# Four-layer transformer with sparse, differential, latent and convolutional token mixing

A Trainium2 kernel in Tile, and a series of changes to it. Each change is traced through the code, then its result is given.

The kernel runs four layers over 256 tokens of width 1024, each a token mixer followed by a feed-forward part, with `x` kept in SBUF. Weights stream by DMA into `raw` tiles, and `load_split` cuts them into a high part `wh` and a low part `wl`, which `mm3` multiplies as three products into PSUM. The eight PSUM banks are shared out as three accumulators in `psA`, two transpose tiles in `psT`, two score tiles in `psS` and one tile `R` in `psR`. A generator, `ada_steps`, computes modulation vectors and is advanced a few steps at a time by `fill` among the matmuls, with `drain` finishing it. Semaphores are generated from tile dependencies, and a tile that finds no free slot of its tag waits until an earlier one has had its last access.

## The inputs

The reference program's inputs, by name, type and shape:

~~~text
x: float32 [1, 256, 1024]
c: float32 [1, 1024]
positions: int32 [1, 256]
ada_w: float32 [2, 1024, 6144]
ada_b: float32 [2, 6144]
attn_norm: float32 [2, 1024]
ffn_norm: float32 [2, 1024]
ffn_w_gate: float32 [2, 1024, 2816]
ffn_w_up: float32 [2, 1024, 2816]
ffn_w_down: float32 [2, 2816, 1024]
sp_w_in: float32 [1, 1024, 2840]
sp_w_out: float32 [1, 1024, 1024]
moba_q_norm: float32 [1, 64]
moba_k_norm: float32 [1, 64]
nsa_q_norm: float32 [1, 64]
nsa_k_norm: float32 [1, 3, 64]
nsa_cmp_pos: float32 [1, 2, 32, 64]
nsa_cmp_w1: float32 [1, 2, 32, 64, 256]
nsa_cmp_w2: float32 [1, 2, 256, 64]
diff_w_in: float32 [1, 1024, 3072]
diff_w_out: float32 [1, 1024, 1024]
diff_q_norm: float32 [1, 64]
diff_k_norm: float32 [1, 64]
diff_lambda: float32 [1, 4, 64]
diff_out_norm: float32 [1, 128]
c_2: float32 [1, 1024]
ctx_2: float32 [1, 256, 1024]
c_ctx_2: float32 [1024]
ada_w_2: float32 [2, 1024, 6144]
ada_b_2: float32 [2, 6144]
ln_g_2: float32 [2, 2, 1024]
ln_b_2: float32 [2, 2, 1024]
mix_in_w_2: float32 [1, 1024, 1056]
pool_w_2: float32 [1, 4, 128, 128]
pool_scale_2: float32 [1, 512]
q_norm_2: float32 [1, 256]
q_up_2: float32 [1, 256, 768]
kv_norm_2: float32 [1, 256]
kv_up_2: float32 [1, 256, 1024]
mix_out_w_2: float32 [1, 1024, 1024]
ffn_gate_2: float32 [1, 1024, 2816]
ffn_up_2: float32 [1, 1024, 2816]
ffn_down_2: float32 [1, 2816, 1024]
hy_in_w_2: float32 [1, 1024, 3072]
hy_conv_w_2: float32 [1, 3, 3072]
hy_conv_b_2: float32 [1, 3072]
hy_fw1_2: float32 [1, 33, 64]
hy_fb1_2: float32 [1, 64]
hy_fw2_2: float32 [1, 64, 64]
hy_fb2_2: float32 [1, 64]
hy_fw3_2: float32 [1, 64, 64]
hy_fb3_2: float32 [1, 64]
hy_fout_2: float32 [1, 64, 2048]
hy_freq_2: float32 [1, 64]
hy_skip_2: float32 [1, 1024]
hy_out_w_2: float32 [1, 1024, 1024]
router_w_2: float32 [1, 1024, 8]
moe_gate_2: float32 [1, 8, 1024, 3584]
moe_up_2: float32 [1, 8, 1024, 3584]
moe_down_2: float32 [1, 8, 3584, 1024]
~~~

## The kernel

This version passes the check below. Parts that the changes do not touch are left out, as marked.

~~~python
import math
from contextlib import ExitStack
import numpy as np
import concourse.bass as bass
import concourse.tile as tile
from concourse import mybir
F32 = mybir.dt.float32
F32R = mybir.dt.float32r
BF16 = mybir.dt.bfloat16
I32 = mybir.dt.int32
AF = mybir.ActivationFunctionType
OP = mybir.AluOpType
AX = mybir.AxisListType
PSUM = bass.MemoryType.PSUM
P = 128
S = 256
D = 1024
KT = D // P
FF = 2816
FE = 3584
NE = 8
FILL = 3
ALPHA = (2.0 * 2) ** 0.25
MSCALE = 96 ** -0.5
NEG = -float(2.0 ** 100)
SCALE = 0.125
EPS = 1e-6
LAM_INIT = 0.8 - 0.6 * float(np.exp(-0.3 * 1))
class Pack:
    def __init__(self):
        self.blocks, self.off = [], 0
    def add(self, parts):
        kc = len(parts[0][1]) // P
        n = sum(c1 - c0 for _, _, c0, c1 in parts)
        self.blocks.append((self.off, kc, n, parts))
        self.off += P * kc * n
        return len(self.blocks) - 1
# ... lines 38 to 52 left out
def pack_cols(m, k, chunks, rows=None):
    rows = rows or list(range(k))
    pk = Pack()
    for c0, c1 in chunks:
        kc = min(k // P, 2048 // (c1 - c0))
        for k0 in range(0, k // P, kc):
            kk = min(kc, k // P - k0)
            pk.add([(m, rows[k0 * P:(k0 + kk) * P], c0, c1)])
    return pk
def pack_wide(m, k, n, rows=None):
    rows = rows or list(range(k))
    pk = Pack()
    for k0 in range(0, k // P, 2):
        pk.add([(m, rows[k0 * P:(k0 + 2) * P], 0, n)])
    return pk
def pack_pair(g, u, k, f, step=256):
    pk = Pack()
    for c0 in range(0, f, step):
        for k0 in range(0, k // P, 4):
            r = list(range(k0 * P, (k0 + 4) * P))
            pk.add([(g, r, c0, c0 + step), (u, r, c0, c0 + step)])
    return pk
SP_CHUNKS = [(2048, 2560), (2560, 2840), (1536, 2048), (0, 512), (512, 1024), (1024, 1536)]
SP_ROWS = [512 + (a + 4 * s) * 64 + d for a in range(4) for s in range(2) for d in range(64)] + list(range(512))
C512 = lambda n: [(i, i + 512) for i in range(0, n, 512)]
PACKS = {
# ... lines 79 to 93 left out
COLS = ["c", "c2", "cctx", "an0", "an1", "fn0", "fn1", "moba_q", "moba_k", "nsa_q", "nsa_k0", "nsa_k1", "nsa_k2",
        "diff_q", "diff_k", "diff_o", "lg00", "lg01", "lg10", "lb00", "lb01", "lb10", "qnm", "kvnm", "pscale",
        "hw0", "hw1", "hw2", "hb", "hskip", "fb1", "fb2", "fb3", "freq"]
COLN = {n: 1 for n in COLS}
COLN.update({n: 8 for n in ("c", "c2", "cctx", "an0", "an1", "fn0", "fn1", "lg00", "lg01", "lg10", "lb00", "lb01", "lb10", "hskip")})
COLN.update({"qnm": 2, "kvnm": 2, "pscale": 4, "hw0": 24, "hw1": 24, "hw2": 24, "hb": 24})
COLO = {}
# ... lines 101 to 104 left out
NCOLS = _o
KINDS = ["moba_q", "moba_k", "nsa_q", "nsa_k0", "nsa_k1", "nsa_k2", "diff_q", "diff_k"]
# ... lines 107 to 196 left out
def body(ctx, tc, A, out, stop=None, start=0):
    nc = tc.nc
    V, SC, G, T = nc.vector, nc.scalar, nc.gpsimd, nc.tensor
    pool = lambda n, b, **k: ctx.enter_context(tc.tile_pool(name=n, bufs=b, **k))
    cst = pool("cst", 1)
    xp = pool("xp", 1)
    xT = pool("xT", 1)
    rawp = pool("raw", 4)
    splp = pool("spl", 3)
    adap = pool("adap", 2)
    gatep = pool("gatep", 3)
    tmp = pool("tmp", 2)
    sm = pool("sm", 2)
    psA = pool("psA", 3, space=PSUM)
    psT = pool("psT", 2, space=PSUM)
    psS = pool("psS", 2, space=PSUM)
    psR = pool("psR", 1, space=PSUM)
    acc_t = lambda: psA.tile([P, 512], F32, name="acc")
    tr_t = lambda: psT.tile([P, 512], F32, name="tr")
    sc_t = lambda: psS.tile([P, 512], F32, name="sc")
    cols = cst.tile([P, NCOLS], F32, name="cols")
    nc.sync.dma_start(cols, A["cols"])
    C = lambda n: cols[:, COLO[n]:COLO[n] + COLN[n]]
    x = xp.tile([P, 2, D], F32, name="x")
    nc.sync.dma_start(x, A["x"].rearrange("(t p) d -> p t d", p=P))
    jp = cst.tile([P, P], I32, name="jp")
    G.iota(jp, pattern=[[1, P]], base=0, channel_multiplier=-1)
    ident = cst.tile([P, P], F32, name="ident")
    V.tensor_scalar(ident, jp, 0.0, None, op0=OP.is_equal)
    identb = cst.tile([P, P], BF16, name="identb")
    V.tensor_copy(identb, ident)
    maskb = cst.tile([P, P], BF16, name="maskb")
    V.tensor_scalar(maskb, jp, 0.0, NEG, op0=OP.is_gt, op1=OP.mult)
    pj = cst.tile([P, 4], I32, name="pj")
    G.iota(pj, pattern=[[-32, 4]], base=0, channel_multiplier=1)
    pjf = cst.tile([P, 4], F32, name="pjf")
    V.tensor_scalar(pjf, pj, 0.0, None, op0=OP.is_equal)
    sel4 = cst.tile([P, 32], F32, name="sel4")
    V.tensor_tensor(sel4, ident[:, 0:32], ident[:, 32:64], op=OP.add)
    V.tensor_tensor(sel4, sel4, ident[:, 64:96], op=OP.add)
    V.tensor_tensor(sel4, sel4, ident[:, 96:128], op=OP.add)
    def rsqrt(v, n):
        y = sm.tile([P, n], F32, name="rsq_y", tag=f"rsq_y{n}")
        t = sm.tile([P, n], F32, name="rsq_t", tag=f"rsq_t{n}")
        V.tensor_scalar(y.bitcast(I32), v.bitcast(I32), 1, None, op0=OP.logical_shift_right)
        V.tensor_scalar(y.bitcast(I32), y.bitcast(I32), -1, 0x5F3759DF, op0=OP.mult, op1=OP.add)
        for _ in range(3):
            V.tensor_tensor(t, y, y, op=OP.mult)
            V.tensor_tensor(t, t, v, op=OP.mult)
            V.tensor_scalar(t, t, -0.5, 1.5, op0=OP.mult, op1=OP.add)
            V.tensor_tensor(y, y, t, op=OP.mult)
        return y
    def load_split(flat, blk):
        off, kc, n, _ = blk
        w = rawp.tile([P, 2048], F32, name="raw")
        nc.sync.dma_start(w[:, :kc * n], flat[off:off + P * kc * n].rearrange("(p x) -> p x", p=P))
        per = max(1, min(kc, 1024 // n))
        res = []
        for k0 in range(0, kc, per):
            m = min(per, kc - k0) * n
            ws = w[:, k0 * n:k0 * n + m]
            h = splp.tile([P, 1024], F32R, name="wh")
            SC.activation(h[:, :m], ws, AF.Copy)
            l = splp.tile([P, 1024], F32R, name="wl")
            V.tensor_tensor(l[:, :m], ws, h[:, :m].bitcast(F32), op=OP.subtract)
            for k in range(m // n):
                res.append((h[:, k * n:(k + 1) * n], l[:, k * n:(k + 1) * n]))
        return res
    def mm3(acc, xh, xl, h, l, start, stop):
        T.matmul(acc, xh, h, start=start, stop=False)
        T.matmul(acc, xl, h, start=False, stop=False)
        T.matmul(acc, xh, l, start=False, stop=stop)
    tsl = lambda t: slice(t * P, (t + 1) * P)
    def acc4():
        return [[acc_t(), acc_t()], [acc_t(), sc_t()]]
    def linear(xh, xl, flat, pk, b0, nk, two=None):
        n = pk.blocks[b0][2]
        accs = [acc_t(), (two or acc_t)()]
        k = 0
        while k < nk:
            blk = pk.blocks[b0]
            for h, l in load_split(flat, blk):
                for t in range(2):
                    mm3(accs[t][:, :n], xh[:, k, tsl(t)], xl[:, k, tsl(t)], h, l, k == 0, k == nk - 1)
                k += 1
            b0 += 1
        fill(FILL)
        return accs, b0
    def linear_wide(xh, xl, flat, pk, nk):
        accs = acc4()
        k = 0
        for blk in pk.blocks:
            for h, l in load_split(flat, blk):
                for t in range(2):
                    for n in range(2):
                        ns = slice(n * 512, (n + 1) * 512)
                        mm3(accs[t][n], xh[:, k, tsl(t)], xl[:, k, tsl(t)], h[:, ns], l[:, ns], k == 0, k == nk - 1)
                k += 1
            fill(FILL)
        return accs
    def ada_steps(w, b, rep, modT, gates, pieces, ctxT=None):
        for q in pieces:
            R = psR.tile([P, 512], F32, name="R")
            for k in range(KT):
                t = adap.tile([P, 1024], F32, name="adaw")
                nc.sync.dma_start(t, w[k * P:(k + 1) * P, q * D:(q + 1) * D])
                for j in range(4):
                    T.matmul(R[32 * j:32 * j + 32, 0:256], rep[:, k, :], t[:, j * 256:(j + 1) * 256],
                             start=(k == 0), stop=(k == KT - 1))
                yield
            bt = tmp.tile([P, 256], F32, name="adab", tag="t2k", bufs=3)
            nc.sync.dma_start(bt, bass.AP(tensor=b.tensor, offset=b.offset + q * D, ap=[[256, 4], [0, 32], [1, 256]]))
            Rs = tmp.tile([P, 256], F32, name="adas", tag="t2k", bufs=3)
            V.tensor_tensor(Rs, R[:, 0:256], bt, op=OP.add)
            if q in gates:
                for h in range(2):
                    bc = tr_t()
                    for j in range(2):
                        T.matmul(bc[:, j * 256:(j + 1) * 256], pjf[:, 2 * h + j:2 * h + j + 1].to_broadcast([P, P]), Rs,
                                 start=True, stop=True)
                    SC.copy(gates[q][:, h * 512:(h + 1) * 512], bc)
                continue
            tr = tr_t()
            for c in range(2):
                T.transpose(tr[:, c * P:(c + 1) * P], Rs[:, c * P:(c + 1) * P], ident)
            trv = tr[:, 0:256].rearrange("p (c j z) -> p c j z", c=2, j=4)
            V.tensor_copy(modT[:, q * 8:(q + 1) * 8].rearrange("p (j c) -> p c j", j=4), trv[:, :, :, 0])
            if ctxT is not None and q < 2:
                V.tensor_copy(ctxT[:, q * 8:(q + 1) * 8].rearrange("p (j c) -> p c j", j=4), trv[:, :, :, 16])
            yield
    filler = [iter(())]
    def fill(n):
        for _ in range(n):
            next(filler[0], None)
    def silu_rep(name, parts, width):
        s = cst.tile([P, 8 * len(parts)], F32, name=name + "_s")
        rep = cst.tile([P, 8, 32], F32, name=name)
        for i, n in enumerate(parts):
            SC.activation(s[:, i * 8:(i + 1) * 8], C(n), AF.Silu)
            V.tensor_copy(rep[:, :, i * width:(i + 1) * width], s[:, i * 8:(i + 1) * 8, None].to_broadcast([P, 8, width]))
        return rep
    def to_T(src, scol, bcol, nk=KT, pl=None, full=None):
        xh = pl.tile([P, nk, S], F32R, name="oh") if pl else xT.tile([P, nk, S], F32R, name="xh")
        xl = pl.tile([P, nk, S], F32R, name="ol") if pl else xT.tile([P, nk, S], F32R, name="xl")
        for kp in range(nk // 2):
# ... lines 342 to 348 left out
            if full is None:
                xm = tmp.tile([P, 2, S], F32, name="xm", tag="t2k", bufs=3)
# ... lines 351 to 358 left out
    def rms_T(x, ss, gain, modT, i_sh, i_sc):
        v = sm.tile([P, 2], F32, name="rv")
        V.tensor_reduce(v, ss, axis=AX.X, op=OP.add)
        V.tensor_scalar(v, v, 1.0 / D, EPS, op0=OP.mult, op1=OP.add)
        r = rsqrt(v, 2)
        scol = sm.tile([P, KT], F32, name="scol")
        V.scalar_tensor_tensor(scol, modT[:, i_sc * 8:i_sc * 8 + 8], 1.0, gain, op0=OP.add, op1=OP.mult)
        def norm(t, n):
            xt = tmp.tile([P, 512], F32, name="xn", bufs=3)
            V.tensor_scalar(xt, x[:, t, n * 512:(n + 1) * 512], r[:, t:t + 1], None, op0=OP.mult)
            return xt
        return to_T(norm, scol, modT[:, i_sh * 8:i_sh * 8 + 8])
    def sumsq(x):
        ss = sm.tile([P, 2, 2], F32, name="ss")
        for t in range(2):
            for n in range(2):
                j = tmp.tile([P, 512], BF16, name="junk")
                SC.activation(j, x[:, t, n * 512:(n + 1) * 512], AF.Square, accum_out=ss[:, t, n:n + 1])
        return ss
    def residual(accs, gate, x):
        xn = x
        ss = sm.tile([P, 2, 2], F32, name="ss")
        for t in range(2):
            for n in range(2):
                ns = slice(n * 512, (n + 1) * 512)
                y = tmp.tile([P, 512], F32, name="yg", tag="t2k", bufs=3)
                V.tensor_tensor(y, accs[t][n], gate[:, ns], op=OP.mult)
                V.tensor_tensor(xn[:, t, ns], y, x[:, t, ns], op=OP.add)
                j = tmp.tile([P, 512], BF16, name="junk")
                SC.activation(j, xn[:, t, ns], AF.Square, accum_out=ss[:, t, n:n + 1])
        return xn, ss
    def ffn(xh, xl, gu, gu_pk, dn, dn_pk, nf, fp):
        hh = fp.tile([P, nf, S], F32R, name="hh")
        hl = fp.tile([P, nf, S], F32R, name="hl")
        b = 0
        for c in range(nf // 2):
            accs, b = linear(xh, xl, gu, gu_pk, b, KT, sc_t)
            hs = []
            for t in range(2):
                g = tmp.tile([P, 256], F32, name="fg")
                SC.activation(g, accs[t][:, 0:256], AF.Silu)
                h = tmp.tile([P, 256], F32, name="fh")
# ... lines 401 to 403 left out
            for t in range(2):
                for j in range(2):
                    T.transpose(tr[:, j * S + t * P:j * S + (t + 1) * P], hs[t][:, j * P:(j + 1) * P], ident)
            tv = tr.rearrange("p (j s) -> p j s", j=2)
            SC.activation(hh[:, 2 * c:2 * c + 2], tv, AF.Copy)
# ... lines 409 to 411 left out
    def make_rope():
        pos = cst.tile([P, 2], I32, name="pos")
        nc.sync.dma_start(pos, A["pos"])
        inv = cst.tile([P, 8], F32, name="inv")
        nc.sync.dma_start(inv, A["inv_freq"])
        gr = cst.tile([P, len(KINDS), 16], F32, name="gr")
        nc.sync.dma_start(gr.rearrange("p k d -> p (k d)"), A["rope_g"])
        posf = sm.tile([P, 2], F32, name="posf")
        V.tensor_copy(posf, pos)
        ang = sm.tile([P, 2, 8], F32, name="ang")
        for t in range(2):
            V.tensor_scalar(ang[:, t], inv, posf[:, t:t + 1], None, op0=OP.mult)
        cs = cst.tile([P, 2, 2, 8], F32, name="cs")
# ... lines 425 to 427 left out
        tab = cst.tile([P, len(KINDS), 2, 2, 16], F32, name="ropetab")
# ... lines 429 to 437 left out
    def sin_of(dst, ang, shift, shape, pl=None):
# ... lines 439 to 444 left out
        ki = pl.tile(shape, I32, name="sk_i")
        kf = pl.tile(shape, F32, name="sk_f")
# ... lines 447 to 449 left out
        r = pl.tile(shape, F32, name="sk_r")
# ... lines 451 to 458 left out
    def qk_norm_rope(views, kinds, mp, tag, order=None):
        nh = [v.shape[1] for v in views[0]]
        tot = sum(nh)
        q = mp.tile([P, 2, tot, 64], F32, name="qn" + tag, tag=f"qn{tot}")
        v = sm.tile([P, 2 * tot], F32, name="qv", tag=f"qv{tot}")
        for t in range(2):
            o = 0
            for vw, h in zip(views[t], nh):
                sq = mp.tile([P, 8, 64], F32, name="sq")
# ... lines 468 to 485 left out
        rt = mp.tile([P, 2, tot, 2, 16], F32, name="rt", tag="rt")
# ... lines 487 to 499 left out
    def pair_T(q, h0, npair, kind, mp, tag):
        o = mp.tile([P, npair, S], F32, name="T" + tag, tag="T" + tag)
        for a0 in range(0, npair, 2):
            n = min(2, npair - a0)
            tr = tr_t()
            for a in range(n):
                for t in range(2):
                    T.transpose(tr[:, a * S + t * P:a * S + (t + 1) * P],
                                q[:, t, h0 + 2 * (a0 + a):h0 + 2 * (a0 + a) + 2, :].rearrange("p h d -> p (h d)"), ident)
            SC.activation(o[:, a0:a0 + n], tr[:, :n * S].rearrange("p (a s) -> p a s", a=n), AF.Copy, scale=C(kind))
        return o
    def softmax_pair(qT, kT, mp):
        mx = sm.tile([P, 4], F32, name="mx")
        nb = sm.tile([P, 4], F32, name="nb")
        sums = sm.tile([P, 4], F32, name="sums")
        scs, ps = [], []
        for i in range(2):
            r = slice(64 * i, 64 * i + 64)
            sc = sc_t()
            T.matmul(sc[:, 0:128], qT[r, 0:128], kT[r, 0:128], start=True, stop=False)
            T.matmul(sc[:, 128:384], qT[r, 128:256], kT[r, 0:256], start=False, stop=False)
            scs.append(sc)
        for i in range(2):
            T.matmul(scs[i][:, 0:128], identb, maskb, start=False, stop=False)
            T.matmul(scs[i][:, 256:384], identb, maskb, start=False, stop=True)
        for i in range(2):
            V.tensor_reduce(mx[:, 2 * i:2 * i + 1], scs[i][:, 0:128], axis=AX.X, op=OP.max)
            V.tensor_reduce(mx[:, 2 * i + 1:2 * i + 2], scs[i][:, 128:384], axis=AX.X, op=OP.max)
            V.tensor_scalar(nb[:, 2 * i:2 * i + 2], mx[:, 2 * i:2 * i + 2], -SCALE, None, op0=OP.mult)
            p = mp.tile([P, 384], F32, name="p", bufs=3)
            SC.activation(p[:, 0:128], scs[i][:, 0:128], AF.Exp, bias=nb[:, 2 * i:2 * i + 1], scale=SCALE,
                          accum_out=sums[:, 2 * i:2 * i + 1])
            SC.activation(p[:, 128:384], scs[i][:, 128:384], AF.Exp, bias=nb[:, 2 * i + 1:2 * i + 2], scale=SCALE,
                          accum_out=sums[:, 2 * i + 1:2 * i + 2])
            ps.append(p)
        rs = sm.tile([P, 4], F32, name="rs")
        V.reciprocal(rs, sums)
        return ps, rs
    def p_T(p, mp):
        tr = tr_t()
        for j in range(3):
            T.transpose(tr[:, tsl(j)], p[:, tsl(j)], ident)
        pT = mp.tile([P, 384], F32, name="pT", bufs=3)
        V.tensor_copy(pT, tr[:, 0:384])
        return pT
    def av_T(o, i, pT, v_of_k, start, stop):
        r = slice(64 * i, 64 * i + 64)
        T.matmul(o[r, 0:256], v_of_k(0), pT[:, 0:256], start=start, stop=False, skip_group_check=True)
        T.matmul(o[r, 128:256], v_of_k(1), pT[:, 256:384], start=False, stop=stop, skip_group_check=True)
    def split_out(oh, ol, k, o):
        SC.activation(oh[:, k], o, AF.Copy)
        V.tensor_tensor(ol[:, k], o, oh[:, k].bitcast(F32), op=OP.subtract)
    def sparse(xh, xl, mp):
# ... lines 553 to 556 left out
        vcs = mp.tile([P, 2, 2, 128], F32, name="vcs")
# ... lines 558 to 561 left out
        vw = mp.tile([P, 2, 128], F32, name="vw")
        gts = mp.tile([P, 2, 24], F32, name="gts")
# ... lines 564 to 570 left out
        w2 = mp.tile([P, 2, 2, 64], F32, name="cw2")
        nc.sync.dma_start(w2, A["cmp_w2"])
        cpos = mp.tile([P, 2, 16], F32, name="cpos")
        nc.sync.dma_start(cpos, A["cmp_pos"])
        cmask = mp.tile([P, 2, 2, 16], F32, name="cmask")
        nc.sync.dma_start(cmask, A["cmp_mask"])
        kcT = mp.tile([P, 16], F32, name="kcT")
        vc = mp.tile([P, 4, 128], F32, name="vc")
        V.memset(vc, 0.0)
        for kv in range(2):
            blk = mp.tile([P, 16, 32], F32, name="blk", bufs=1)
# ... lines 582 to 600 left out
            for q in range(2):
                w1 = rawp.tile([P, 2048], F32, name="raw")
# ... lines 603 to 608 left out
            hs = mp.tile([P, 256], F32, name="cmph", bufs=1)
# ... lines 610 to 613 left out
            hc = mp.tile([P, 2, 32], F32, name="cmphc", bufs=1)
            pc = sm.tile([P, 2, 1], F32, name="cmpp")
            V.tensor_copy(pc, ht[:, 0:64].rearrange("p (e n) -> p e n", e=2)[:, :, 30:31])
            ex = mp.tile([P, 2, 32], F32, name="cmpe")
# ... lines 618 to 643 left out
        for g in range(2):
# ... lines 645 to 650 left out
            e = mp.tile([P, 4, 2, 32], F32, name="cpe", bufs=2)
# ... lines 652 to 656 left out
            cm = sm.tile([P, 8], F32, name="cm")
# ... lines 658 to 670 left out
            pt = mp.tile([P, 256], F32, name="pcT", bufs=2)
            SC.copy(pt, tr[:, 0:256])
            pcT.append(pt)
        oh = mp.tile([P, 8, S], F32R, name="oh")
        ol = mp.tile([P, 8, S], F32R, name="ol")
# ... lines 676 to 701 left out
        mv = mp.tile([P, 2, 512], F32, name="mv")
# ... lines 703 to 715 left out
    def diff(xh, xl, mp):
        flat, pk = A["diff_w_in"], PACKS["diff_w_in"]
        lp = mp.tile([P, 4, 64], F32, name="lp")
        nc.sync.dma_start(lp.rearrange("p a d -> p (a d)"), bass.AP(tensor=A["lam"].tensor, offset=A["lam"].offset, ap=[[0, P], [1, 256]]))
        lm = mp.tile([P, 2, 64], F32, name="lm")
        V.tensor_tensor(lm, lp[:, 0:4:2], lp[:, 1:4:2], op=OP.mult)
        ls = sm.tile([P, 2], F32, name="ls")
        V.tensor_reduce(ls, lm, axis=AX.X, op=OP.add)
        SC.activation(ls, ls, AF.Exp)
        nlam = sm.tile([P, 1], F32, name="nlam")
        V.tensor_tensor(nlam, ls[:, 1:2], ls[:, 0:1], op=OP.subtract)
        V.tensor_scalar(nlam, nlam, -LAM_INIT, None, op0=OP.add)
        gcol = sm.tile([P, 1], F32, name="gcol")
        V.tensor_scalar(gcol, C("diff_o"), 1.0 - LAM_INIT, None, op0=OP.mult)
        q8 = lambda a: a.rearrange("p (h d) -> p h d", d=64)
        QT, KTt, VV = [], [], []
        nch = 0
        oh = mp.tile([P, 8, S], F32R, name="oh")
        ol = mp.tile([P, 8, S], F32R, name="ol")
        for half in range(2):
            for kind, store, ci in (("diff_q", QT, half), ("diff_k", KTt, 2 + half)):
                accs, _ = linear(xh, xl, flat, pk, 2 * ci, KT)
                n_ = qk_norm_rope([[q8(accs[t])] for t in range(2)], [kind], mp, "D")
                store.append(pair_T(n_, 0, 4, kind, mp, kind))
            accs, _ = linear(xh, xl, flat, pk, 2 * (4 + half), KT)
            v = mp.tile([P, 2, 512], F32, name="dv", bufs=2)
            for t in range(2):
                SC.copy(v[:, t], accs[t])
            for a0 in (0, 2):
                on = acc_t()
                ov = on.rearrange("p (t h d) -> p t h d", t=2, h=2)
                for a in (a0, a0 + 1):
                    ps, rs = softmax_pair(QT[half][:, a], KTt[half][:, a], mp)
                    V.tensor_scalar(rs[:, 2:4], rs[:, 2:4], nlam, None, op0=OP.mult)
                    for j, cs in ((0, slice(0, 128)), (1, slice(128, 384))):
                        V.tensor_scalar(ps[1][:, cs], ps[1][:, cs], rs[:, 2 + j:3 + j], None, op0=OP.mult)
                        V.scalar_tensor_tensor(ps[0][:, cs], ps[0][:, cs], rs[:, j:j + 1], ps[1][:, cs], op0=OP.mult, op1=OP.add)
                    pT = p_T(ps[0], mp)
                    vs = slice(a * P, (a + 1) * P)
                    T.matmul(ov[:, 0, a - a0], pT[:, 0:128], v[:, 0, vs], start=True, stop=True)
                    T.matmul(ov[:, 1, a - a0], pT[:, 128:256], v[:, 0, vs], start=True, stop=False)
                    T.matmul(ov[:, 1, a - a0], pT[:, 256:384], v[:, 1, vs], start=False, stop=True)
                vv = sm.tile([P, 4], F32, name="dvv")
                sq = mp.tile([P, 8, 64], F32, name="sq")
                SC.activation(sq.rearrange("p a b -> p (a b)"), on, AF.Square)
                V.tensor_reduce(vv, sq.rearrange("p (h a) b -> p h (a b)", a=2), axis=AX.X, op=OP.add)
                V.tensor_scalar(vv, vv, 1.0 / 128, EPS, op0=OP.mult, op1=OP.add)
                r = rsqrt(vv, 4)
                onn = mp.tile([P, 4, P], F32, name="onn")
                V.tensor_tensor(onn, on.rearrange("p (h d) -> p h d", h=4), r[:, :, None].to_broadcast([P, 4, P]), op=OP.mult)
                tr = tr_t()
                for j in range(2):
                    for t in range(2):
                        T.transpose(tr[:, j * S + t * P:j * S + (t + 1) * P], onn[:, t * 2 + j], ident)
                k = half * 4 + a0
                om = tmp.tile([P, 2, S], F32, name="xm", tag="t2k", bufs=3)
# ... lines 772 to 774 left out
                V.tensor_tensor(ol[:, k:k + 2], om, oh[:, k:k + 2].bitcast(F32), op=OP.subtract)
        return linear_wide(oh, ol, A["diff_w_out"], PACKS["diff_w_out"], KT)
    def store(x):
        nc.sync.dma_start(out.rearrange("(t p) d -> p t d", p=P), x)
    def plus_one(modT, i):
        s = sm.tile([P, KT], F32, name="scol")
        V.tensor_scalar(s, modT[:, i * 8:i * 8 + 8], 1.0, None, op0=OP.add)
        return s
    def rows_of(x):
        return lambda t, n: x[:, t, n * 512:(n + 1) * 512]
    def ln_rows(l, j):
        rows = []
        for n in ("ln_g", "ln_b"):
            t = lnp.tile([P, D], F32, name=n)
            src = A[n][l, j]
            nc.sync.dma_start(t, bass.AP(tensor=src.tensor, offset=src.offset, ap=[[0, P], [1, D]]))
            rows.append(t)
        return rows
    def ln_residual(y_of, gate, x, rows):
        st = sm.tile([P, 2, 2, 6], F32, name="bst")
        for t in range(2):
            for n in range(2):
                ns = slice(n * 512, (n + 1) * 512)
                y = tmp.tile([P, 512], F32, name="yg", tag="t2k", bufs=3)
                V.tensor_tensor(y, y_of(t, n), gate[:, ns], op=OP.mult)
                V.scalar_tensor_tensor(x[:, t, ns], x[:, t, ns], ALPHA, y, op0=OP.mult, op1=OP.add)
                V.bn_stats(st[:, t, n], x[:, t, ns])
        mv = sm.tile([P, 2, 2], F32, name="bmv")
        for t in range(2):
            V.bn_aggr(mv[:, t], st[:, t])
        vv = sm.tile([P, 2], F32, name="bvv")
        V.tensor_scalar(vv, mv[:, :, 1], 1e-5, None, op0=OP.add)
        r = rsqrt(vv, 2)
        nm = sm.tile([P, 2], F32, name="bnm")
        V.tensor_tensor(nm, mv[:, :, 0], r, op=OP.mult)
        V.tensor_scalar(nm, nm, -1.0, None, op0=OP.mult)
        def norm(t, n):
            ns = slice(n * 512, (n + 1) * 512)
            z = tmp.tile([P, 512], F32, name="xn", bufs=3)
            V.tensor_scalar(z, x[:, t, ns], r[:, t:t + 1], nm[:, t:t + 1], op0=OP.mult, op1=OP.add)
            G.tensor_tensor(x[:, t, ns], z, rows[0][:, ns], op=OP.mult)
            G.tensor_tensor(x[:, t, ns], x[:, t, ns], rows[1][:, ns], op=OP.add)
            return z
        return norm
    def ln_cols(l, j, modT, i_sh, i_sc):
        g, b = C(f"lg{l}{j}"), C(f"lb{l}{j}")
        sc1 = plus_one(modT, i_sc)
        bcol = sm.tile([P, KT], F32, name="bcol")
        V.tensor_tensor(bcol, sc1, b, op=OP.mult)
        V.tensor_tensor(bcol, bcol, modT[:, i_sh * 8:i_sh * 8 + 8], op=OP.add)
        V.tensor_tensor(sc1, sc1, g, op=OP.mult)
        return sc1, bcol
    def latent_T(accs, n, gain, mp, tag):
        ss = sm.tile([P, 2], F32, name="lss")
        for t in range(2):
            j = tmp.tile([P, 512], BF16, name="junk")
# ... lines 831 to 834 left out
        h = mp.tile([P, nk, S], F32R, name="lh", bufs=2)
        l = mp.tile([P, nk, S], F32R, name="ll", bufs=2)
        tr = tr_t()
        for t in range(2):
            z = tmp.tile([P, 512], F32, name="xn", bufs=3)
            V.tensor_scalar(z[:, :n], accs[t][:, :n], r[:, t:t + 1], None, op0=OP.mult)
            for k in range(nk):
                T.transpose(tr[:, k * S + t * P:k * S + (t + 1) * P], z[:, tsl(k)], ident)
        xm = tmp.tile([P, 2, S], F32, name="xm", tag="t2k", bufs=3)
        for k in range(nk):
            SC.activation(h[:, k], tr[:, k * S:(k + 1) * S], AF.Copy, scale=gain[:, k:k + 1])
            V.tensor_scalar(xm[:, k], tr[:, k * S:(k + 1) * S], gain[:, k:k + 1], None, op0=OP.mult)
        V.tensor_tensor(l, xm, h.bitcast(F32), op=OP.subtract)
        return h, l
    def axial_rope(v, t, nh, mp, ax):
        w = mp.tile([P, 2, 8, 32], F32, name="axw")
        a, b = w[:, 0, :nh], w[:, 1, :nh]
        bc = lambda c: c[:, None].to_broadcast([P, nh] + list(c.shape[1:]))
        G.tensor_tensor(a, v, bc(ax[:, t, 0]), op=OP.mult)
        v4 = v.rearrange("p h (x y d) -> p h x y d", x=2, y=2)
        b4 = b.rearrange("p h (x y d) -> p h x y d", x=2, y=2)
        s4 = ax[:, t, 1].rearrange("p (x y d) -> p x y d", x=2, y=2)
        for x_ in range(2):
            for y in range(2):
                G.tensor_tensor(b4[:, :, x_, y], v4[:, :, x_, 1 - y], bc(s4[:, x_, y]), op=OP.mult)
        G.tensor_tensor(v, a, b, op=OP.add)
    def pool_mla(xh, xl, ch, cl, mp):
        flat, pk = A["mix_in"], PACKS["mix_in"]
        ax = mp.tile([P, 2, 2, 32], F32, name="ax")
        nc.sync.dma_start(ax, A["axial"])
        b = 0
        accs = sum(acc4(), [])
        src = [(xh, xl, 0), (xh, xl, 1), (ch, cl, 0), (ch, cl, 1)]
        k = 0
        while k < KT:
            for h, l in load_split(flat, pk.blocks[b]):
                for acc, (sh, sl, t) in zip(accs, src):
                    mm3(acc[:, :288], sh[:, k, tsl(t)], sl[:, k, tsl(t)], h, l, k == 0, k == KT - 1)
                k += 1
            b += 1
        kr = mp.tile([P, 4, 32], F32, name="kr")
# ... lines 876 to 879 left out
        lat = [latent_T(accs[2 * s:2 * s + 2], 256, C("kvnm"), mp, "k") for s in range(2)]
        accs, b = linear(xh, xl, flat, pk, b, KT)
        qlat = latent_T(accs, 256, C("qnm"), mp, "q")
        kT = mp.tile([P, 8, 512], F32, name="kT")
        vv = mp.tile([P, 4, 8, 64], F32, name="vv")
        kw = load_split(A["kv_up"], PACKS["kv_up"].blocks[0])
        for s in (1, 0):
            h, l = lat[s]
            accs = acc4()
            for k in range(2):
                for t in range(2):
                    for n in range(2):
                        ns = slice(n * 512, (n + 1) * 512)
                        mm3(accs[t][n], h[:, k, tsl(t)], l[:, k, tsl(t)], kw[k][0][:, ns], kw[k][1][:, ns], k == 0, k == 1)
            for t in range(2):
                kb = (2 if s == 0 else 0) + t
                kf = mp.tile([P, 8, 96], F32, name="kf")
                G.tensor_copy(kf[:, :, 64:96], kr[:, 2 * s + t, None, :].to_broadcast([P, 8, 32]))
                for n in range(2):
                    av = accs[t][n].rearrange("p (h c d) -> p h c d", h=4, c=2)
                    SC.copy(kf[:, n * 4:(n + 1) * 4, 0:64], av[:, :, 0])
                    V.tensor_copy(vv[:, kb, n * 4:(n + 1) * 4], av[:, :, 1])
                for n in range(2):
                    tr = tr_t()
                    for j in range(4):
                        T.transpose(tr[0:96, tsl(j)], kf[:, n * 4 + j], ident)
                    (V.tensor_copy if n else SC.copy)(kT[0:96, n * 4:(n + 1) * 4, tsl(kb)],
                                                      tr[0:96].rearrange("p (h s) -> p h s", h=4))
        qw = load_split(A["q_up"], PACKS["q_up"].blocks[0])
        accs = acc4()
        for k in range(2):
            for t in range(2):
                for n, ns in ((0, slice(0, 384)), (1, slice(384, 768))):
                    mm3(accs[t][n][:, 0:384], qlat[0][:, k, tsl(t)], qlat[1][:, k, tsl(t)], qw[k][0][:, ns], qw[k][1][:, ns], k == 0, k == 1)
        qT = mp.tile([P, 8, S], F32, name="qT")
        for t in range(2):
            qf = mp.tile([P, 8, 96], F32, name="kf")
# ... lines 917 to 919 left out
            for n in range(2):
                tr = tr_t()
                for j in range(4):
                    T.transpose(tr[0:96, tsl(j)], qf[:, n * 4 + j], ident)
                V.tensor_copy(qT[0:96, n * 4:(n + 1) * 4, tsl(t)], tr[0:96].rearrange("p (h s) -> p h s", h=4))
        oh = mp.tile([P, 8, S], F32R, name="oh")
        ol = mp.tile([P, 8, S], F32R, name="ol")
        for hp in range(4):
            o = acc_t()
            for i in range(2):
                h = 2 * hp + i
                for t in range(2):
                    sc = sc_t()
                    T.matmul(sc, qT[0:96, h, tsl(t)], kT[0:96, h], start=True, stop=True)
                    mx = sm.tile([P, 1], F32, name="mmx")
                    V.tensor_reduce(mx, sc, axis=AX.X, op=OP.max)
                    V.tensor_scalar(mx, mx, -MSCALE, None, op0=OP.mult)
                    p = mp.tile([P, 512], F32, name="mp_p", bufs=2)
                    su = sm.tile([P, 1], F32, name="msu")
# ... lines 939 to 944 left out
                    pT = mp.tile([P, 512], F32, name="mp_pT", bufs=2)
# ... lines 946 to 950 left out
        band = rawp.tile([P, 4, 2, S], F32, name="band", tag="raw")
        nc.sync.dma_start(band, A["band"])
        accs, b = linear(xh, xl, flat, pk, b, KT)
        upw = rawp.tile([P, 2048], F32, name="upw", tag="raw")
# ... lines 955 to 959 left out
        for g in range(4):
# ... lines 961 to 963 left out
            ds_ = tmp.tile([P, 2, S], F32, name="xm", tag="t2k", bufs=3)
# ... lines 965 to 971 left out
    def hyena_spectrum(Kd):
        with tc.tile_pool(name="filt", bufs=1) as fp:
            dft = fp.tile([P, 2, 2, S], F32, name="dft")
            nc.sync.dma_start(dft, A["dft"])
            w = {}
            for n, sh in (("hy_fw1", [33, 64]), ("hy_fw2", [64, 64]), ("hy_fw3", [64, 64]), ("hy_fout", [64, 2 * D])):
                w[n] = fp.tile([P, sh[1]], F32, name=n)
                nc.sync.dma_start(w[n][0:sh[0]], A[n])
            h = fp.tile([P, S], F32, name="zf")
            nc.sync.dma_start(h[0:33], A["zfeat"])
            dec = fp.tile([P, 2, D], F32, name="dec")
            nc.sync.dma_start(dec, A["decay"])
            kin = 33
            for i in (1, 2, 3):
                ps = tr_t()
                T.matmul(ps[0:64, 0:S], w[f"hy_fw{i}"][0:kin], h[0:kin], start=True, stop=True)
                arg = fp.tile([64, S], F32, name="farg")
                V.tensor_scalar(arg, ps[0:64, 0:S], C(f"fb{i}")[0:64], C("freq")[0:64], op0=OP.add, op1=OP.mult)
                h = fp.tile([P, S], F32, name="fh", bufs=2)
                sin_of(h[0:64], arg, 0.0, [64, S], fp)
                kin = 64
            sd = [fp.tile([P, 2, D], F32, name=n) for n in ("fsum", "fdif")]
            for t in range(2):
                for n in range(2):
                    ns = slice(n * 512, (n + 1) * 512)
                    hs = []
                    for d in range(2):
                        ps = acc_t()
                        T.matmul(ps, h[0:64, tsl(t)], w["hy_fout"][0:64, d * D + n * 512:d * D + (n + 1) * 512], start=True, stop=True)
                        hv = fp.tile([P, 512], F32, name=f"fhv{d}")
# ... lines 1002 to 1007 left out
            for n in range(2):
                ns = slice(n * 512, (n + 1) * 512)
                kn = rawp.tile([P, 2, 2, 512], F32, name="kn", tag="raw")
# ... lines 1011 to 1017 left out
    def hyena(xh, xl, Kd, mp):
        flat, pk = A["hy_in"], PACKS["hy_in"]
        dft = mp.tile([P, 2, 2, S], F32, name="dft")
        nc.sync.dma_start(dft, A["dft"])
        idft = mp.tile([P, 2, 2, S], F32, name="idft")
        nc.sync.dma_start(idft, A["idft"])
        vT = mp.tile([P, 8, S], F32, name="vT")
        vt = mp.tile([P, 2, D], F32, name="vt")
        b = 0
        def conv(b, ch0, dst_of):
            accs, b = linear(xh, xl, flat, pk, b, KT)
            zs = mp.tile([P, 2, 512], F32, name="zs")
# ... lines 1030 to 1044 left out
        for half in range(2):
            x1 = mp.tile([P, 4, S], F32, name="x1")
# ... lines 1047 to 1054 left out
        Y = [mp.tile([P, 2, D], F32, name=n) for n in ("Yr", "Ys")]
        for n in range(2):
            ns = slice(n * 512, (n + 1) * 512)
            K = rawp.tile([P, 2, 2, 512], F32, name="kn", tag="raw")
            nc.sync.dma_start(K, Kd[n])
            for f in range(2):
                X = []
# ... lines 1062 to 1066 left out
                for i, (ka, kb, op) in enumerate(((0, 1, OP.subtract), (1, 0, OP.add))):
                    m = tmp.tile([P, 512], F32, name="hm", tag="t2k", bufs=3)
# ... lines 1069 to 1071 left out
        oh = mp.tile([P, 8, S], F32R, name="oh")
        ol = mp.tile([P, 8, S], F32R, name="ol")
        for c in range(8):
            if c % 4 == 0:
                x0 = mp.tile([P, 4, S], F32, name="x0")
# ... lines 1077 to 1081 left out
            y = tmp.tile([P, S], F32, name="hy", tag="fh")
# ... lines 1083 to 1087 left out
    def route(zT, mp):
        rw = mp.tile([P, KT, NE], F32, name="rw")
        nc.sync.dma_start(rw, A["router"])
        io = mp.tile([P, NE], I32, name="io")
        G.iota(io, pattern=[[1, NE]], base=0, channel_multiplier=0)
        iof = mp.tile([P, NE], F32, name="iof")
        V.tensor_copy(iof, io)
        comb = mp.tile([P, 2, NE], F32, name="comb")
        for t in range(2):
# ... lines 1097 to 1099 left out
            lg = sm.tile([P, NE], F32, name="lg")
            V.tensor_copy(lg, ps[:, 0:NE])
            top = sm.tile([P, 8], F32, name="top")
            V.max(top, lg)
            ix = sm.tile([P, 8], mybir.dt.uint32, name="ix")
            V.max_index(ix, top, lg)
            ixf = sm.tile([P, 8], F32, name="ixf")
            V.tensor_copy(ixf, ix)
            e = sm.tile([P, 2], F32, name="re")
            nb = sm.tile([P, 1], F32, name="rnb")
            V.tensor_scalar(nb, top[:, 0:1], -1.0, None, op0=OP.mult)
            su = sm.tile([P, 1], F32, name="rsu")
# ... lines 1112 to 1114 left out
            m = sm.tile([P, NE], F32, name="rm")
# ... lines 1116 to 1119 left out
    def moe(xh, xl, zT, mp):
        comb = route(zT, mp)
        y = mp.tile([P, 2, D], F32, name="moey")
        for e in range(NE):
            accs = ffn(xh, xl, A[f"moe_gu{e}"], PACKS["moe_gu"], A[f"moe_d{e}"], PACKS["moe_d"], FE // P, mp)
            for t in range(2):
                for n in range(2):
                    ns = slice(n * 512, (n + 1) * 512)
                    if e == 0:
                        V.tensor_scalar(y[:, t, ns], accs[t][n], comb[:, t, 0:1], None, op0=OP.mult)
                    else:
                        V.scalar_tensor_tensor(y[:, t, ns], accs[t][n], comb[:, t, e:e + 1], y[:, t, ns], op0=OP.mult, op1=OP.add)
        return y
    dram = pool("dram", 1, space=bass.MemoryType.DRAM)
    Kd = [dram.tile([P, 2, 2, 512], F32, name=f"Kd{n}") for n in range(2)]
    hyena_spectrum(Kd)
    srep = silu_rep("srep", ["c"], 32)
    make_rope()
    gates = {}
    def new_mod(i):
        modT = cst.tile([P, 48], F32, name=f"modT{i}")
        ga = gatep.tile([P, D], F32, name="gate")
        gf = gatep.tile([P, D], F32, name="gate")
        return modT, ga, gf
    def ada(i, w, b, rep, pieces, mod, ctxT=None):
        return ada_steps(w, b, rep, mod[0], {2: mod[1], 5: mod[2]}, pieces, ctxT)
    def drain():
        for _ in filler[0]:
            pass
    srep2 = silu_rep("srep2", ["c2", "cctx"], 16)
    ctxT = cst.tile([P, 16], F32, name="ctxT")
    mods = [None] * 4
    def start_mod(i, pieces=range(6)):
        if mods[i] is None:
            mods[i] = new_mod(i)
        w, b = (A["ada_w"], A["ada_b"]) if i < 2 else (A["ada_w_2"], A["ada_b_2"])
        filler[0] = ada(i, w[i % 2], b[i % 2], srep if i < 2 else srep2, pieces, mods[i], ctxT if i == 2 else None)
    if start == 0:
        start_mod(0, (0, 1))
    else:
        start_mod(2)
    drain()
    ss = sumsq(x)
    for i in range(2 if start == 0 else 0):
        modT, ga, gf = mods[i]
        xh, xl = rms_T(x, ss, C(f"an{i}"), modT, 0, 1)
        with tc.tile_pool(name=f"mix{i}", bufs=1) as mp:
            if i == 0:
                start_mod(0, (2, 3, 4, 5))
            accs = (sparse if i == 0 else diff)(xh, xl, mp)
            drain()
            x, ss = residual(accs, ga, x)
        if stop == f"a{i}":
            return store(x)
        xh, xl = rms_T(x, ss, C(f"fn{i}"), modT, 3, 4)
        with tc.tile_pool(name=f"ffn{i}", bufs=1) as fp:
            start_mod(i + 1)
# ... lines 1177 to 1179 left out
        if stop == f"f{i}":
            return store(x)
    lnp = pool("lnp", 1)
    for l in range(2):
        modT, ga, gf = mods[2 + l]
        if l == 0:
            xh, xl = to_T(rows_of(x), plus_one(modT, 1), modT[:, 0:8])
        else:
            xh, xl = to_T(norm, *ln_cols(0, 1, modT, 0, 1))
        if l == 0:
            with tc.tile_pool(name="mla", bufs=1) as mp:
                def ctx_rows(t, n):
                    cx = tmp.tile([P, 512], F32, name="xn", bufs=3)
                    nc.sync.dma_start(cx, A["ctx"][t * P:(t + 1) * P, n * 512:(n + 1) * 512])
                    return cx
# ... lines 1195 to 1197 left out
        else:
            with tc.tile_pool(name="hyena", bufs=1) as mp:
# ... lines 1200 to 1207 left out
        if l == 1:
            zT = rawp.tile([P, KT, S], F32, name="zT", tag="raw")
        xh, xl = to_T(norm, *ln_cols(l, 0, modT, 3, 4), full=zT)
        with tc.tile_pool(name=f"ffn{2 + l}", bufs=1) as fp:
# ... lines 1212 to 1229 left out
def kernel(**inputs):
# ... lines 1231 to 1234 left out
    for n, v in lay_out(inputs).items():
        arrays[f"in_{n}"] = v
        aps[n] = nc.dram_tensor(f"in_{n}", v.shape, mybir.dt.from_np(v.dtype), kind="ExternalInput").ap()
    o = nc.dram_tensor("out_0_dram", (S, D), F32, kind="ExternalOutput").ap()
# ... lines 1239 to 1244 left out
~~~

## The check

Each version is built for the chip and then run in the instruction-level simulator with its race detector on. The run must end, and the outputs must be finite and agree with the reference within bounds. A version can fail by a data race (a PSUM bank conflict among them), a semaphore race, a deadlock, NaN or inf, wrong values, a read of memory that it has not written, or a refusal by the build. The simulator fills memory that was never written with NaN and refuses most reads of bytes that still belong to an earlier tile. Tile gives a tile its slot at its first write; tiles of one tag take their slots in the order in which the code first writes them, while other ready work may be reordered; a deadlock over slots is found when the kernel is built.

## Change 1, to the kernel above

~~~diff
--- before.py
+++ after.py
@@ -741,33 +741,34 @@
             v = mp.tile([P, 2, 512], F32, name="dv", bufs=2)
             for t in range(2):
                 SC.copy(v[:, t], accs[t])
-            for a0 in (0, 2):
-                on = acc_t()
-                ov = on.rearrange("p (t h d) -> p t h d", t=2, h=2)
-                for a in (a0, a0 + 1):
-                    ps, rs = softmax_pair(QT[half][:, a], KTt[half][:, a], mp)
-                    V.tensor_scalar(rs[:, 2:4], rs[:, 2:4], nlam, None, op0=OP.mult)
-                    for j, cs in ((0, slice(0, 128)), (1, slice(128, 384))):
-                        V.tensor_scalar(ps[1][:, cs], ps[1][:, cs], rs[:, 2 + j:3 + j], None, op0=OP.mult)
-                        V.scalar_tensor_tensor(ps[0][:, cs], ps[0][:, cs], rs[:, j:j + 1], ps[1][:, cs], op0=OP.mult, op1=OP.add)
-                    pT = p_T(ps[0], mp)
-                    vs = slice(a * P, (a + 1) * P)
-                    T.matmul(ov[:, 0, a - a0], pT[:, 0:128], v[:, 0, vs], start=True, stop=True)
-                    T.matmul(ov[:, 1, a - a0], pT[:, 128:256], v[:, 0, vs], start=True, stop=False)
-                    T.matmul(ov[:, 1, a - a0], pT[:, 256:384], v[:, 1, vs], start=False, stop=True)
-                vv = sm.tile([P, 4], F32, name="dvv")
+            on = [acc_t() for _ in range(2)]
+            for a in range(4):
+                ps, rs = softmax_pair(QT[half][:, a], KTt[half][:, a], mp)
+                V.tensor_scalar(rs[:, 2:4], rs[:, 2:4], nlam, None, op0=OP.mult)
+                for j, cs in ((0, slice(0, 128)), (1, slice(128, 384))):
+                    V.tensor_scalar(ps[1][:, cs], ps[1][:, cs], rs[:, 2 + j:3 + j], None, op0=OP.mult)
+                    V.scalar_tensor_tensor(ps[0][:, cs], ps[0][:, cs], rs[:, j:j + 1], ps[1][:, cs], op0=OP.mult, op1=OP.add)
+                pT = p_T(ps[0], mp)
+                vs = slice(a * P, (a + 1) * P)
+                T.matmul(on[0][:, vs], pT[:, 0:128], v[:, 0, vs], start=True, stop=True)
+                T.matmul(on[1][:, vs], pT[:, 128:256], v[:, 0, vs], start=True, stop=False)
+                T.matmul(on[1][:, vs], pT[:, 256:384], v[:, 1, vs], start=False, stop=True)
+            vv = sm.tile([P, 8], F32, name="dvv")
+            for t in range(2):
                 sq = mp.tile([P, 8, 64], F32, name="sq")
-                SC.activation(sq.rearrange("p a b -> p (a b)"), on, AF.Square)
-                V.tensor_reduce(vv, sq.rearrange("p (h a) b -> p h (a b)", a=2), axis=AX.X, op=OP.add)
-                V.tensor_scalar(vv, vv, 1.0 / 128, EPS, op0=OP.mult, op1=OP.add)
-                r = rsqrt(vv, 4)
-                onn = mp.tile([P, 4, P], F32, name="onn")
-                V.tensor_tensor(onn, on.rearrange("p (h d) -> p h d", h=4), r[:, :, None].to_broadcast([P, 4, P]), op=OP.mult)
+                SC.activation(sq.rearrange("p a b -> p (a b)"), on[t], AF.Square)
+                V.tensor_reduce(vv[:, t * 4:t * 4 + 4], sq.rearrange("p (h a) b -> p h (a b)", a=2), axis=AX.X, op=OP.add)
+            V.tensor_scalar(vv, vv, 1.0 / 128, EPS, op0=OP.mult, op1=OP.add)
+            r = rsqrt(vv, 8)
+            onn = mp.tile([P, 2, 4, P], F32, name="onn")
+            for t in range(2):
+                V.tensor_tensor(onn[:, t], on[t].rearrange("p (h d) -> p h d", h=4), r[:, t * 4:t * 4 + 4, None].to_broadcast([P, 4, P]), op=OP.mult)
+            for a in range(0, 4, 2):
                 tr = tr_t()
                 for j in range(2):
                     for t in range(2):
-                        T.transpose(tr[:, j * S + t * P:j * S + (t + 1) * P], onn[:, t * 2 + j], ident)
-                k = half * 4 + a0
+                        T.transpose(tr[:, j * S + t * P:j * S + (t + 1) * P], onn[:, t, a + j], ident)
+                k = half * 4 + a
                 om = tmp.tile([P, 2, S], F32, name="xm", tag="t2k", bufs=3)
                 tv = tr.rearrange("p (j s) -> p j s", j=2)
                 SC.activation(oh[:, k:k + 2], tv, AF.Copy, scale=gcol)
~~~

The change makes `diff` gather all four heads of a half in two `acc_t` banks, one per token tile, and normalise and transpose them together. Two things are to be checked: whether each head's two-matmul group in `on[1]` closes before another `start=True` reaches that bank, and whether `onn[:, t, a + j]` carries the head and token tile that `oh[:, k:k + 2]` expects.

In `on[1]` head `a` owns the columns `vs`: a `start=True` product from `pT[:, 128:256]`, then a `start=False` product from `pT[:, 256:384]`. All of these write one bank of one tile, and matmuls into the same bank of a tile keep code order on the TensorE queue, so head `a + 1` writes the bank after head `a`'s second product. The Trainium skill's page "PSUM — Partial Sum Buffer" says that a starting matmul clears the bank's written bits and not its data, so finished columns survive. In `on[0]` every group is a single matmul. For slots, `SC.copy(v[:, t], accs[t])` frees `linear`'s tiles without needing `on`.

`sq` of `on[t]` reduces to four sums at `vv[:, t * 4:t * 4 + 4]`, and the matching part of `r` scales `onn[:, t]`, so axis 1 is the token tile and axis 2 the head. `onn[:, t, a + j]` is transposed to columns `j * S + t * P`, making `tv[:, j]` head `a + j` over 256 tokens. With `k = half * 4 + a` it lands at index `half * 4 + a + j`; `a` of 0 and 2 covers four heads once.

Verdict: it passes the check.

Result: the version passed the check.

## Change 2, on top of change 1

~~~diff
--- before.py
+++ after.py
@@ -207,10 +207,9 @@
     gatep = pool("gatep", 3)
     tmp = pool("tmp", 2)
     sm = pool("sm", 2)
-    psA = pool("psA", 3, space=PSUM)
+    psA = pool("psA", 4, space=PSUM)
     psT = pool("psT", 2, space=PSUM)
     psS = pool("psS", 2, space=PSUM)
-    psR = pool("psR", 1, space=PSUM)
     acc_t = lambda: psA.tile([P, 512], F32, name="acc")
     tr_t = lambda: psT.tile([P, 512], F32, name="tr")
     sc_t = lambda: psS.tile([P, 512], F32, name="sc")
@@ -267,11 +266,9 @@
         T.matmul(acc, xl, h, start=False, stop=False)
         T.matmul(acc, xh, l, start=False, stop=stop)
     tsl = lambda t: slice(t * P, (t + 1) * P)
-    def acc4():
-        return [[acc_t(), acc_t()], [acc_t(), sc_t()]]
-    def linear(xh, xl, flat, pk, b0, nk, two=None):
+    def linear(xh, xl, flat, pk, b0, nk):
         n = pk.blocks[b0][2]
-        accs = [acc_t(), (two or acc_t)()]
+        accs = [acc_t() for _ in range(2)]
         k = 0
         while k < nk:
             blk = pk.blocks[b0]
@@ -283,7 +280,7 @@
         fill(FILL)
         return accs, b0
     def linear_wide(xh, xl, flat, pk, nk):
-        accs = acc4()
+        accs = [[acc_t() for _ in range(2)] for _ in range(2)]
         k = 0
         for blk in pk.blocks:
             for h, l in load_split(flat, blk):
@@ -294,9 +291,9 @@
                 k += 1
             fill(FILL)
         return accs
-    def ada_steps(w, b, rep, modT, gates, pieces, ctxT=None):
+    def ada_steps(w, b, rep, modT, gates, pieces, ctxT=None, bank=None):
         for q in pieces:
-            R = psR.tile([P, 512], F32, name="R")
+            R = (bank or sc_t)()
             for k in range(KT):
                 t = adap.tile([P, 1024], F32, name="adaw")
                 nc.sync.dma_start(t, w[k * P:(k + 1) * P, q * D:(q + 1) * D])
@@ -392,7 +389,7 @@
         hl = fp.tile([P, nf, S], F32R, name="hl")
         b = 0
         for c in range(nf // 2):
-            accs, b = linear(xh, xl, gu, gu_pk, b, KT, sc_t)
+            accs, b = linear(xh, xl, gu, gu_pk, b, KT)
             hs = []
             for t in range(2):
                 g = tmp.tile([P, 256], F32, name="fg")
@@ -864,7 +861,7 @@
         ax = mp.tile([P, 2, 2, 32], F32, name="ax")
         nc.sync.dma_start(ax, A["axial"])
         b = 0
-        accs = sum(acc4(), [])
+        accs = [acc_t() for _ in range(4)]
         src = [(xh, xl, 0), (xh, xl, 1), (ch, cl, 0), (ch, cl, 1)]
         k = 0
         while k < KT:
@@ -886,7 +883,7 @@
         kw = load_split(A["kv_up"], PACKS["kv_up"].blocks[0])
         for s in (1, 0):
             h, l = lat[s]
-            accs = acc4()
+            accs = [[acc_t() for _ in range(2)] for _ in range(2)]
             for k in range(2):
                 for t in range(2):
                     for n in range(2):
@@ -907,7 +904,7 @@
                     (V.tensor_copy if n else SC.copy)(kT[0:96, n * 4:(n + 1) * 4, tsl(kb)],
                                                       tr[0:96].rearrange("p (h s) -> p h s", h=4))
         qw = load_split(A["q_up"], PACKS["q_up"].blocks[0])
-        accs = acc4()
+        accs = [[acc_t() for _ in range(2)] for _ in range(2)]
         for k in range(2):
             for t in range(2):
                 for n, ns in ((0, slice(0, 384)), (1, slice(384, 768))):
@@ -1142,19 +1139,19 @@
         ga = gatep.tile([P, D], F32, name="gate")
         gf = gatep.tile([P, D], F32, name="gate")
         return modT, ga, gf
-    def ada(i, w, b, rep, pieces, mod, ctxT=None):
-        return ada_steps(w, b, rep, mod[0], {2: mod[1], 5: mod[2]}, pieces, ctxT)
+    def ada(i, w, b, rep, pieces, mod, ctxT=None, bank=None):
+        return ada_steps(w, b, rep, mod[0], {2: mod[1], 5: mod[2]}, pieces, ctxT, bank)
     def drain():
         for _ in filler[0]:
             pass
     srep2 = silu_rep("srep2", ["c2", "cctx"], 16)
     ctxT = cst.tile([P, 16], F32, name="ctxT")
     mods = [None] * 4
-    def start_mod(i, pieces=range(6)):
+    def start_mod(i, pieces=range(6), bank=None):
         if mods[i] is None:
             mods[i] = new_mod(i)
         w, b = (A["ada_w"], A["ada_b"]) if i < 2 else (A["ada_w_2"], A["ada_b_2"])
-        filler[0] = ada(i, w[i % 2], b[i % 2], srep if i < 2 else srep2, pieces, mods[i], ctxT if i == 2 else None)
+        filler[0] = ada(i, w[i % 2], b[i % 2], srep if i < 2 else srep2, pieces, mods[i], ctxT if i == 2 else None, bank)
     if start == 0:
         start_mod(0, (0, 1))
     else:
@@ -1166,7 +1163,7 @@
         xh, xl = rms_T(x, ss, C(f"an{i}"), modT, 0, 1)
         with tc.tile_pool(name=f"mix{i}", bufs=1) as mp:
             if i == 0:
-                start_mod(0, (2, 3, 4, 5))
+                start_mod(0, (2, 3, 4, 5), acc_t)
             accs = (sparse if i == 0 else diff)(xh, xl, mp)
             drain()
             x, ss = residual(accs, ga, x)
~~~

The change drops `psR`, gives `psA` a fourth buffer, takes the accumulators of `linear`, `linear_wide` and `pool_mla` from it, and puts `R` in `sc_t`, or in `acc_t` during `sparse`. Two things are to be checked: whether an `R` from `sc_t` leaves `psS` able to serve the score tiles, and whether `psA` can serve an open `R` and `linear_wide`'s four `accs` in `sparse`.

Outside `sparse`, `R` takes one of the two `psS` slots. In `softmax_pair` the products, reductions and `AF.Exp` reads of `scs[0]` never name `scs[1]`, so the two score tiles can pass through one slot in turn. `R` itself reads `adaw` tiles and `rep`. That place holds.

In `sparse`, `linear_wide` opens four `acc_t` tiles, all of `psA`, and `residual` frees them through `V.tensor_tensor(y, accs[t][n], gate[:, ns], op=OP.mult)`. The filler spends eight steps on piece 2 and nine each on 3 and 4, so step 27 opens the `R` of piece 5. Six `SP_CHUNKS` at `FILL = 3` spend 18; `linear_wide`, two `k` per block, spends three after each of four blocks. Step 27 follows its third block, so this `R` stands behind the four `accs` and waits for one.

`y` has `tag="t2k"`, and so has that piece's `Rs`, which the code writes earlier, in `drain()`. First writes keep that order. `R` waits for a `psA` slot, the slot for `y`, `y` for `Rs`, and `Rs` for `R`: a deadlock.

Verdict: it deadlocks.

Result: the version deadlocked.

~~~text
DeadlockException: Deadlock detected!
Tile adaw_2336 (needed by I-2337, InstDMACopy from kernel.py::299) is waiting for a slot of tag 'adaw' (without tag= or offset=, a tile's tag is its name) of pool 'adap' (bufs=2); all of that tag's slots are held by adaw_2290, adaw_2330.
Tile acc_2289 (needed by I-2292, InstMatmult from kernel.py::301) is waiting for a slot of tag 'acc' (without tag= or offset=, a tile's tag is its name) of pool 'psA' (bufs=4); all of that tag's slots are held by acc_2133, acc_2134, acc_2135, acc_2136.
Tile wh_2531 (needed by I-2532, InstActivation from kernel.py::258) is waiting for a slot of tag 'wh' (without tag= or offset=, a tile's tag is its name) of pool 'spl' (bufs=3); all of that tag's slots are held by wh_2493, wh_2497, wh_2527.
[cut]
~~~

## Change 3, on top of change 1

~~~diff
--- before.py
+++ after.py
@@ -207,10 +207,9 @@
     gatep = pool("gatep", 3)
     tmp = pool("tmp", 2)
     sm = pool("sm", 2)
-    psA = pool("psA", 3, space=PSUM)
+    psA = pool("psA", 4, space=PSUM)
     psT = pool("psT", 2, space=PSUM)
     psS = pool("psS", 2, space=PSUM)
-    psR = pool("psR", 1, space=PSUM)
     acc_t = lambda: psA.tile([P, 512], F32, name="acc")
     tr_t = lambda: psT.tile([P, 512], F32, name="tr")
     sc_t = lambda: psS.tile([P, 512], F32, name="sc")
@@ -267,11 +266,9 @@
         T.matmul(acc, xl, h, start=False, stop=False)
         T.matmul(acc, xh, l, start=False, stop=stop)
     tsl = lambda t: slice(t * P, (t + 1) * P)
-    def acc4():
-        return [[acc_t(), acc_t()], [acc_t(), sc_t()]]
-    def linear(xh, xl, flat, pk, b0, nk, two=None):
+    def linear(xh, xl, flat, pk, b0, nk):
         n = pk.blocks[b0][2]
-        accs = [acc_t(), (two or acc_t)()]
+        accs = [acc_t() for _ in range(2)]
         k = 0
         while k < nk:
             blk = pk.blocks[b0]
@@ -283,7 +280,7 @@
         fill(FILL)
         return accs, b0
     def linear_wide(xh, xl, flat, pk, nk):
-        accs = acc4()
+        accs = [[acc_t() for _ in range(2)] for _ in range(2)]
         k = 0
         for blk in pk.blocks:
             for h, l in load_split(flat, blk):
@@ -294,9 +291,9 @@
                 k += 1
             fill(FILL)
         return accs
-    def ada_steps(w, b, rep, modT, gates, pieces, ctxT=None):
+    def ada_steps(w, b, rep, modT, gates, pieces, ctxT=None, bank=None):
         for q in pieces:
-            R = psR.tile([P, 512], F32, name="R")
+            R = (bank or sc_t)()
             for k in range(KT):
                 t = adap.tile([P, 1024], F32, name="adaw")
                 nc.sync.dma_start(t, w[k * P:(k + 1) * P, q * D:(q + 1) * D])
@@ -392,7 +389,7 @@
         hl = fp.tile([P, nf, S], F32R, name="hl")
         b = 0
         for c in range(nf // 2):
-            accs, b = linear(xh, xl, gu, gu_pk, b, KT, sc_t)
+            accs, b = linear(xh, xl, gu, gu_pk, b, KT)
             hs = []
             for t in range(2):
                 g = tmp.tile([P, 256], F32, name="fg")
@@ -864,7 +861,7 @@
         ax = mp.tile([P, 2, 2, 32], F32, name="ax")
         nc.sync.dma_start(ax, A["axial"])
         b = 0
-        accs = sum(acc4(), [])
+        accs = [acc_t() for _ in range(4)]
         src = [(xh, xl, 0), (xh, xl, 1), (ch, cl, 0), (ch, cl, 1)]
         k = 0
         while k < KT:
@@ -886,7 +883,7 @@
         kw = load_split(A["kv_up"], PACKS["kv_up"].blocks[0])
         for s in (1, 0):
             h, l = lat[s]
-            accs = acc4()
+            accs = [[acc_t() for _ in range(2)] for _ in range(2)]
             for k in range(2):
                 for t in range(2):
                     for n in range(2):
@@ -907,7 +904,7 @@
                     (V.tensor_copy if n else SC.copy)(kT[0:96, n * 4:(n + 1) * 4, tsl(kb)],
                                                       tr[0:96].rearrange("p (h s) -> p h s", h=4))
         qw = load_split(A["q_up"], PACKS["q_up"].blocks[0])
-        accs = acc4()
+        accs = [[acc_t() for _ in range(2)] for _ in range(2)]
         for k in range(2):
             for t in range(2):
                 for n, ns in ((0, slice(0, 384)), (1, slice(384, 768))):
@@ -1142,8 +1139,8 @@
         ga = gatep.tile([P, D], F32, name="gate")
         gf = gatep.tile([P, D], F32, name="gate")
         return modT, ga, gf
-    def ada(i, w, b, rep, pieces, mod, ctxT=None):
-        return ada_steps(w, b, rep, mod[0], {2: mod[1], 5: mod[2]}, pieces, ctxT)
+    def ada(i, w, b, rep, pieces, mod, ctxT=None, bank=None):
+        return ada_steps(w, b, rep, mod[0], {2: mod[1], 5: mod[2]}, pieces, ctxT, bank)
     def drain():
         for _ in filler[0]:
             pass
~~~

The change drops `psR`, gives `psA` a fourth buffer for the accumulators of `linear`, `linear_wide` and `pool_mla`, and adds a `bank` argument to `ada`, which `start_mod` does not pass, so `R` comes from `sc_t`. Two things are to be checked: whether `softmax_pair` can get both its `psS` tiles while `R` is open across `fill` steps, and whether `psA` can serve the four `accs` of `linear_wide` and `pool_mla`.

`R` holds one of two `psS` slots between `fill` steps, and the next `R` stands behind the intervening scores in the tag's order. In `softmax_pair`, `scs[0]` takes the other slot. Its products, its mask products, both `V.tensor_reduce` and both `AF.Exp` reads name `scs[0]` and never `scs[1]`. Being ready, they may be placed before the first matmul of `scs[1]`, which then inherits the slot. `R` reads `adaw` tiles and `rep`, so its matmuls wait for no score. One slot serves both tiles.

`psA` has four slots of one bank, which with `psT` and `psS` makes the eight banks. `R` is not among its tiles, so the `Rs` that precedes the `y` of `residual` in tag `t2k` waits for none of the four `accs`. `linear_wide` keeps four tiles open over `k`, and `residual` reads and frees them. In `pool_mla` the four `mix_in` tiles fill `psA` until `latent_T` reads them, and `linear`'s two come after. Each `kv_up` set of four is freed by the copies into `kf` and `vv`, which need no later accumulator, so the next set and `q_up` take slots as these are read. No set exceeds four.

Verdict: it passes the check.

Result: the version passed the check.

## Change 4, on top of change 3

~~~diff
--- before.py
+++ after.py
@@ -207,9 +207,10 @@
     gatep = pool("gatep", 3)
     tmp = pool("tmp", 2)
     sm = pool("sm", 2)
-    psA = pool("psA", 4, space=PSUM)
+    psA = pool("psA", 3, space=PSUM)
     psT = pool("psT", 2, space=PSUM)
     psS = pool("psS", 2, space=PSUM)
+    psR = pool("psR", 1, space=PSUM)
     acc_t = lambda: psA.tile([P, 512], F32, name="acc")
     tr_t = lambda: psT.tile([P, 512], F32, name="tr")
     sc_t = lambda: psS.tile([P, 512], F32, name="sc")
@@ -266,9 +267,11 @@
         T.matmul(acc, xl, h, start=False, stop=False)
         T.matmul(acc, xh, l, start=False, stop=stop)
     tsl = lambda t: slice(t * P, (t + 1) * P)
-    def linear(xh, xl, flat, pk, b0, nk):
+    def acc4():
+        return [[acc_t(), acc_t()], [acc_t(), sc_t()]]
+    def linear(xh, xl, flat, pk, b0, nk, two=None):
         n = pk.blocks[b0][2]
-        accs = [acc_t() for _ in range(2)]
+        accs = [acc_t(), (two or acc_t)()]
         k = 0
         while k < nk:
             blk = pk.blocks[b0]
@@ -1147,11 +1150,11 @@
     srep2 = silu_rep("srep2", ["c2", "cctx"], 16)
     ctxT = cst.tile([P, 16], F32, name="ctxT")
     mods = [None] * 4
-    def start_mod(i, pieces=range(6)):
+    def start_mod(i, pieces=range(6), bank=None):
         if mods[i] is None:
             mods[i] = new_mod(i)
         w, b = (A["ada_w"], A["ada_b"]) if i < 2 else (A["ada_w_2"], A["ada_b_2"])
-        filler[0] = ada(i, w[i % 2], b[i % 2], srep if i < 2 else srep2, pieces, mods[i], ctxT if i == 2 else None)
+        filler[0] = ada(i, w[i % 2], b[i % 2], srep if i < 2 else srep2, pieces, mods[i], ctxT if i == 2 else None, bank)
     if start == 0:
         start_mod(0, (0, 1))
     else:
@@ -1163,7 +1166,7 @@
         xh, xl = rms_T(x, ss, C(f"an{i}"), modT, 0, 1)
         with tc.tile_pool(name=f"mix{i}", bufs=1) as mp:
             if i == 0:
-                start_mod(0, (2, 3, 4, 5))
+                start_mod(0, (2, 3, 4, 5), acc_t)
             accs = (sparse if i == 0 else diff)(xh, xl, mp)
             drain()
             x, ss = residual(accs, ga, x)
~~~

The change returns `psA` to three buffers, restores `psR`, `acc4` and the `two` argument of `linear`, and has `start_mod` pass `acc_t` as the bank for `R` during `sparse`. Two things are to be checked: whether `psA` can serve an `R` held open across `fill` beside the accumulators of `sparse`, and whether the four `acc_t` tiles that `linear_wide` keeps open all get `psA` slots.

`R = (bank or sc_t)()` with `acc_t` puts `R` into tag `acc`, whose pool is back at three slots. Its matmuls read `adaw` tiles and `rep`, and `Rs` reads it afterwards; none of that needs an accumulator, so an `R` opened before `linear_wide` closes and returns its slot. One opened by a `fill` inside `linear_wide` would find no slot before `residual`, whose `y` follows its `Rs` in tag `t2k`. That second fault is met later, because such an `R` stands behind all four `accs` in the tag's order.

`linear_wide` keeps `accs = [[acc_t() for _ in range(2)] for _ in range(2)]`. At `k == 0` three tiles take the three slots, to be held past `k` = 7 until `residual` reads them, and `accs[1][1]` needs a fourth. `h` spans 1024 columns, so each `wh` carries one `k`, and `spl` has three. The tiles of `k` 0, 1 and 2 all await `accs[1][1]`, so `k` = 3 gets none. `accs[1][1]` waits for `k` = 7, `k` = 7 for further `wh` slots, and those for `accs[1][1]`: a deadlock.

Verdict: it deadlocks.

Result: the version deadlocked.

~~~text
DeadlockException: Deadlock detected!
Tile wh_2198 (needed by I-2199, InstActivation from kernel.py::259) is waiting for a slot of tag 'wh' (without tag= or offset=, a tile's tag is its name) of pool 'spl' (bufs=3); all of that tag's slots are held by wh_2142, wh_2146, wh_2194.
Tile raw_2528 (needed by I-2529, InstDMACopy from kernel.py::252) is waiting for a slot of tag 'raw' (without tag= or offset=, a tile's tag is its name) of pool 'raw' (bufs=4); all of that tag's slots are held by raw_2192, raw_2244, raw_2299, raw_2494.
Tile adaw_2339 (needed by I-2340, InstDMACopy from kernel.py::302) is waiting for a slot of tag 'adaw' (without tag= or offset=, a tile's tag is its name) of pool 'adap' (bufs=2); all of that tag's slots are held by adaw_2293, adaw_2333.
[cut]
~~~
